# A change to a kernel

A Trainium2 kernel in raw Bass. Each change is traced through the code before it is run; then its result is given, and at the end why.

## The inputs

From the reference program:

~~~python
D_MODEL = 1024
BATCH = 1
SEQ = 256
DEPTH = 1
POOL_WIDTH = D_MODEL // 2
POOL_GROUPS = 4
POOL_GROUP_DIM = POOL_WIDTH // POOL_GROUPS
POOL_WINDOWS = (2, 4, 8, 16)
N_HEADS = 8
HEAD_DIM = 64
ATTN_WIDTH = N_HEADS * HEAD_DIM
ROT_DIM = HEAD_DIM // 4
ROPE_THETA = 500000.0
IDX_HEADS = 8
IDX_DIM = 64
TOPK_MAX = 256
Q_BLOCK = 128
N_BRANCH = 2
D_FF = 2816
CONV_WIDTH = 3
EPS = 1e-6
IN_SPLITS = (POOL_WIDTH, ATTN_WIDTH, ATTN_WIDTH, ATTN_WIDTH,
             IDX_HEADS * IDX_DIM, IDX_DIM, IDX_HEADS, N_BRANCH * D_MODEL)
D_IN = POOL_WIDTH + 3 * ATTN_WIDTH + IDX_HEADS * IDX_DIM + IDX_DIM + IDX_HEADS + N_BRANCH * D_MODEL
DEPTH_2 = 2
CTX_LEN = 256
GRID_W = 64
N_HEADS_2 = D_MODEL // HEAD_DIM
CONV_CH = D_MODEL // 2
FOURIER_CH = D_MODEL // 2
FOURIER_GROUP = 64
WIN_ROWS = 8
WIN_COLS = 16
D_FF_2 = 4 * D_MODEL
N_MOD = 6
_drawn_inputs = setup_inputs
def setup_inputs(seed=0):
    out = dict(first_inputs(seed))
    for name, value in second_inputs(seed + 1).items():
        if name != "x":
            out[name + "_2"] = value
    return out
def setup_inputs(seed=0):
    import zlib
    import numpy as np
    out = dict(_drawn_inputs(seed))
    spreads = {}
    factors = {'conv_b': 3.897,
     'norm_mix_g_2': 5.655,
     'norm_mlp_g_2': 37.856,
     'na_q_g_2': 200.0,
     'na_k_g_2': 200.0,
     'na_rpb_2': 200.0,
     'ctx_2': 8.0,
     'c_ctx_2': 8.0,
     'na_w_qkv_2': 8.0,
     'na_w_out_2': 8.0}
    for name, (base, spread) in spreads.items():
        noise = np.random.default_rng([zlib.crc32(name.encode()), seed]).standard_normal(out[name].shape)
        drawn = base * np.exp(spread * noise) if base else spread * noise
        out[name] = __import__('jax').numpy.asarray(drawn.astype(out[name].dtype))
    for name, factor in factors.items():
        out[name] = (out[name] * factor).astype(out[name].dtype)
    return out
~~~

## The kernel

This version passes the check below. Parts that the changes do not touch are left out, as marked.

~~~python
import numpy as np
import concourse.bass as bass
from concourse import mybir
P = 128
D = 1024
EPS = 1e-6
BIG = -3.0e38
GONE = -3.4e38
DFF1 = 2816
IN_CHUNKS = 38
WEIGHTS = {
    "w_in": (8, IN_CHUNKS), "pool_w": (1, 4), "w_pool": (4, 8), "w_attn": (4, 8), "w_out": (8, 8),
    "w_up": (8, 44), "w_down": (22, 8),
    "ab_in": (8, 16), "ab_out": (8, 8), "na_in": (8, 24), "na_out": (8, 8),
    "w1_0a": (8, 16), "w1_0b": (8, 16), "w2_0a": (16, 8), "w2_0b": (16, 8), "w1_1": (8, 32), "w2_1": (32, 8),
# ... lines 16 to 28 left out
N_CONSTS = _columns(CONSTS, [
    ("ones", 128), ("ident", 128), ("perm", 128), ("rope_c", 256), ("rope_s", 256), ("causal", 128),
    ("rcnt", 64), ("blocks", 128)])
N_SEQS = _columns(SEQS, [("cs64", 256), ("c_seq", 512), ("s_seq", 512)])
# ... lines 33 to 42 stand in the diff
BANK_READ = {"w_in": "win", "pool_w": "mix_x", "w_pool": "yp", "w_attn": "ya", "w_out": "wout_r", "w_up": "up_conv",
             "w_down": "down_r", "ab_in": "ab", "ab_out": "about_r", "w1_0a": "r0a", "w2_0a": "d0a_r",
             "w1_0b": "r0b", "w2_0b": "d0b_r", "na_in": "na", "na_out": "nao_r", "w1_1": "r1", "w2_1": "d1_r"}
NRAW, NHI = 9, 4
def weight_plan():
    plan, n = [], 0
    for name in ORDER:
        for _ in range(ADA_BEFORE.get(name, 0)):
            plan.append(("ada", n))
            n += 1
        kt, nt = WEIGHTS[name]
        for u in range(-(-kt * nt // 8)):
            plan.append((name, u))
            first, upto = ADA_AFTER.get(name, (0, 0))
            if u > first and (u - first) % 2 and n < upto:
                plan += [("ada", n), ("ada", n + 1)]
# ... lines 59 to 61 left out
PLAN = weight_plan()
UNIT = {key: i for i, key in enumerate(PLAN)}
SPLIT = [i for i, (name, _) in enumerate(PLAN) if name != "ada"]
SPLIT_AT = {PLAN[i]: s for s, i in enumerate(SPLIT)}
# ... lines 66 to 80 left out
def before(name):
    return range(UNIT[name, 0] - ADA_BEFORE.get(name, 0), UNIT[name, 0])
def split_places():
    hi, lo, n_hi, n_lo = {}, {}, 1, 0
    for i, (name, _) in enumerate(PLAN):
        later = [s for s, at in enumerate(SPLIT) if at >= i][:3 if name == "ada" else 4]
        upto = min(later[-1] + 1 if later else len(SPLIT), sum(at < i + NRAW for at in SPLIT))
        hi[i] = range(n_hi, max(n_hi, upto))
        n_hi = max(n_hi, upto)
        ahead = max(n_hi - 1, sum(at <= i for at in SPLIT))
        lo[i] = range(n_lo, max(n_lo, ahead))
        n_lo = max(n_lo, ahead)
    return hi, lo
def mm_counts():
    unit_done, chunk_done, n = {}, {}, 0
    for i, (name, u) in enumerate(PLAN):
        if name == "ada":
# ... lines 98 to 106 left out
            if unit_end:
                unit_done[i] = n
# ... lines 109 to 114 stand in the diff
    return CHUNK_DONE[name, WEIGHTS[name][1] - 1]
IN_TURN = {
# ... lines 117 to 126 left out
    "square_sum": [("n0_sum", 1), ("n1_sum", 1), ("nc_sum", 1), ("nx_sum", 1), ("ng_sum", 1), ("m0_sum", 1), ("na_sum", 1),
# ... lines 128 to 140 left out
class Waits:
    def __init__(self, eng):
        self.eng, self.met = eng, {}
    def wait_ge(self, signal, n):
        n += signal.base
        if n > self.met.get(signal.stem, 0):
            self.eng.wait_ge(signal.sem, n)
            self.met[signal.stem] = n
class Signal:
    def __init__(self, stem, sem, base=0):
        self.stem, self.sem, self.base, self.n = stem, sem, base, 0
# ... lines 152 to 154 left out
class Signals:
    def __init__(self, nc):
        self.nc, self.made = nc, {}
        for stem, turns in IN_TURN.items():
            sem, base = nc.alloc_semaphore("s_" + stem), 0
# ... lines 160 to 173 left out
def launch_program(nc, dram, out):
# ... lines 175 to 178 left out
    MUL, ADD, SUB, MAXOP, MINOP = ALU.mult, ALU.add, ALU.subtract, ALU.max, ALU.min
    S = Signals(nc)
# ... lines 181 to 187 left out
    raw = [sb(f"raw{i}", 1024) for i in range(NRAW)]
    wlo = [sb(f"wlo{i}", 1024, f32r, at=base + 4096 * i) for i in range(NRAW)]
    whi = [sb(f"whi{i}", 1024, f32r) for i in range(NHI)]
    R = sb("R", 8 * 512).rearrange("p (c t) -> p c t", c=8)
# ... lines 192 to 200 left out
    ada = sb("ada", 2 * 96).rearrange("p (l v c) -> p l v c", l=2, v=2)
# ... lines 202 to 207 left out
    sq = [sb(f"sq{i}", 512) for i in range(2)]
# ... lines 209 to 212 left out
    ssum = sb("ssum", 512)
# ... lines 214 to 217 left out
    ps = [nc.alloc_psum_tensor(f"ps{i}", [P, 512], f32)[:, :] for i in range(8)]
# ... lines 219 to 221 left out
    def const(name, i=0, n=None):
        at, m = CONSTS[name]
        n = m if n is None else n
        return con[:, at + i:at + i + n]
# ... lines 226 to 230 left out
    LEFT, RIGHT, WHOLE = slice(0, 256), slice(256, 512), slice(0, 512)
    def plain(ap):
        return ap.bitcast(f32)
# ... lines 234 to 301 left out
    def sync_program(e):
        w = Waits(e)
        def load(i):
            name, u = PLAN[i]
            cols = dram[name].shape[2]
            if i >= NRAW:
                w.wait_ge(S("mm"), UNIT_DONE[i - NRAW])
# ... lines 309 to 311 left out
            e.dma_start(raw[i % NRAW][:, :cols], dram[name][u]).then_inc(S(f"load{i % NRAW}").sem, 16)
        def load_bias(h):
            w.wait_ge(S("mm"), end_of("w2_0b"))
# ... lines 315 to 342 left out
    def tensor_program(e):
        w = Waits(e)
        bank6 = [None]
        def linear(name, T, acts, hi_ready, lo_ready, first=None, during=None, following=None, midway=None,
# ... lines 347 to 349 left out
            for n in range(begin, nt):
                T_, acts_, hi_, lo_ = first if n < early else (T, acts, hi_ready, lo_ready)
# ... lines 352 to 354 left out
                if g >= 3:
                    signal, count = bank_left(*CHUNKS[g - 3])
                    w.wait_ge(S(signal), count)
                for k in range(kt):
                    blk = n * kt + k
                    s = SPLIT_AT[name, blk // 8]
                    c = blk % 8 * 128
                    w_hi = whi[s % NHI][:, c:c + 128]
                    w_lo = wlo[SPLIT[s] % NRAW][:, c:c + 128]
                    ah, al = acts_(k)
                    ah, al = ah[:, :Tn], al[:, :Tn]
                    last = k == kt - 1
                    end = blk % 8 == 7
                    w.wait_ge(S("whi"), s + 1)
# ... lines 369 to 375 stand in the diff
                                lo_(x)
                                m = e.matmul(o, whi[s % NHI][:, 128 * x:128 * x + 128], acts_(x)[1][:, :Tn],
                                             start=False, stop=x == 7)
                            m.then_inc(S("mm").sem, 1)
# ... lines 380 to 386 stand in the diff
                    if last and during:
                        during(n)
                    if midway and k == kt // 2 - 1:
# ... lines 390 to 395 stand in the diff
            return wait
        def ready_low(v_signal, p_signal, per):
# ... lines 398 to 406 left out
        def ada_unit(i):
            iu = UNIT["ada", i]
            l, quad, k, pair = i // 48, i // 16 % 3, i // 2 % 8, i % 2
            slot = iu % NRAW
            w.wait_ge(S(f"load{slot}"), 16 * (iu // NRAW + 1))
# ... lines 412 to 414 left out
            for j in range(2):
                q = 32 * (2 * pair + j)
                m = e.matmul(ps[7][q:q + 32, :], cond[:, k, :], raw[slot][:, 512 * j:512 * j + 512],
                             start=k == 0, stop=k == 7)
            m.then_inc(S("mm").sem, 1)
        def ada_following(name, u):
            i = UNIT[name, u] + 1
# ... lines 422 to 429 stand in the diff
            w.wait_ge(S("ada_copy"), quad + 1)
            free6()
# ... lines 432 to 435 left out
        def written(name, n):
            if (name, n) in ADA_WRITTEN:
                ada_turned(ADA_WRITTEN[name, n])
        def row_sum(bank, total, last, part_signal, part, square_signal, square, done):
            w.wait_ge(S(part_signal), part)
# ... lines 441 to 456 stand in the diff
                m = e.matmul(ps[5][:, k], const("ones"), ssum[:, k], start=True, stop=True)
            m.then_inc(S(st + "_row").sem, 1)
        w.wait_ge(S("ones"), 16)
        for h in range(2):
            w.wait_ge(S("squares"), h + 1)
            for c in range(4):
                m = e.matmul(ps[4][:, :256], const("ones"), squares[h][:, 256 * c:256 * c + 256],
                             start=h == 0 and c == 0, stop=h == 1 and c == 3)
        m.then_inc(S("n0_sum").sem, 1)
        def index_heads(b, first):
            nk = 128 * (b + 1)
            for h in range(first, first + 4):
# ... lines 469 to 503 left out
        def during_in(n):
            m = n - 1
            if m in ROPE:
# ... lines 507 to 510 left out
                e.matmul(ps[6][:, :256], const("perm"), tmp[j % 2][:, :256], start=True, stop=True).then_inc(S("rope_mm").sem, 1)
# ... lines 512 to 526 left out
            written("w_in", n)
        def after_in(u):
# ... lines 529 to 533 left out
            ada_following("w_in", u)
        linear("w_in", 256, lambda k: (Ahi[:, k], Alo[:, k]), ready("n0_hi"), ready("n0_lo"), during=during_in,
               following=after_in, first=(256, lambda k: (E_hi[:, k], E_lo[:, k]), ready("e0_hi"), ready("e0_lo")))
        s = SPLIT_AT["pool_w", 0]
        w_hi, w_lo = whi[s % NHI], wlo[SPLIT[s] % NRAW]
        for n in range(4):
            g = CHUNK_AT["pool_w", n]
            o = ps[g % 3][:, :256]
            signal, count = bank_left(*CHUNKS[g - 3])
            w.wait_ge(S(signal), count)
            w.wait_ge(S("whi"), s + 1)
            w.wait_ge(S("B_hi"), n + 1)
# ... lines 546 to 552 stand in the diff
        linear("w_out", 256, lambda k: (Ahi[:, k], Alo[:, k]), ready("Z_hi"), ready("Z_lo"),
               following=lambda u: ada_following("w_out", u))
        def during_up(n):
            if n == 0:
                row_sum(ps[4][:, :256], ssum[:, :256], sq[1][:, :256], "n1_part", 6, "n1_sq", 8, "n1_sum")
            written("w_up", n)
        linear("w_up", 256, lambda k: (Ahi[:, k], Alo[:, k]), ready("n1_hi"), ready("n1_lo"), during=during_up,
               following=lambda u: ada_following("w_up", u),
               first=(256, lambda k: (E_hi[:, k], E_lo[:, k]), ready("e1_hi"), ready("e1_lo")))
# ... lines 562 to 564 left out
        linear("w_down", 256, lambda k: Hc(k, 256), ready("H_hi"), ready("H_lo"), following=after_down)
        row_sum(ps[5][:, :256], ssum[:, :256], sq[0][:, :256], "nx_part", 6, "nx_sq", 8, "nx_sum")
        w.wait_ge(S("nc_v"), 1)
        row_sum(ps[4][:, :256], ssum_g, sq[1][:, :256], "ng_part", 6, "ng_sq", 8, "ng_sum")
# ... lines 569 to 589 left out
        ada_before("ab_in")
        linear("ab_in", 512, lambda k: (Ahi[:, k], Alo[:, k]), n2_hi, n2_lo, during=during_ab,
               following=lambda u: ada_following("ab_in", u))
# ... lines 593 to 604 left out
        def C_lo(k):
            w.wait_ge(S("C_lo" if k < 4 else "D_lo"), k % 4 + 1)
# ... lines 607 to 622 stand in the diff
                w.wait_ge(S("na_bank"), b - 1)
            else:
                w.wait_ge(S("na_t"), 16)
            return ps[4 + b % 2]
        def head_sum(j, src, T, n):
            w.wait_ge(S("na"), n + 1)
            o = turn_bank("norm", j)[:, :T]
            e.matmul(o, const("blocks"), src, start=True, stop=True).then_inc(S("hn_sum").sem, 1)
# ... lines 631 to 661 left out
        def during_na(n):
            m = n - 1
            if 0 <= m < 24:
# ... lines 665 to 667 left out
                else:
                    w.wait_ge(S("na"), m + 1)
# ... lines 670 to 674 left out
            written("na_in", n)
# ... lines 676 to 683 left out
        linear("na_in", lambda n: 256 if NA_CHUNKS[n][0] == "q" else 512, lambda k: (Ahi[:, k], Alo[:, k]), ready("na_hi", 2),
               ready_low("na_lo", "na_lp", 2), during=during_na, midway=lambda n: after_na(n - 1))
        def out_part(n, pairs):
            g, s = CHUNK_AT["na_out", n], SPLIT_AT["na_out", n]
            o = ps[g % 3][:, :256]
            signal, count = bank_left(*CHUNKS[g - 3])
            w.wait_ge(S(signal), count)
            w.wait_ge(S("whi"), s + 1)
            w.wait_ge(S("wlo"), s + 1)
            for k in pairs:
                w_hi = whi[s % NHI][:, 128 * k:128 * k + 128]
                w_lo = wlo[SPLIT[s] % NRAW][:, 128 * k:128 * k + 128]
                w.wait_ge(S("O2_hi"), k + 1)
                e.matmul(o, w_hi, Ohi[:, k], start=k == 0, stop=False)
# ... lines 698 to 700 left out
                if k == 7:
                    m.then_inc(S("mm").sem, 1)
# ... lines 703 to 723 left out
        linear("w1_1", 256, lambda k: (Ahi[:, k], Alo[:, k]), ready("m1_hi"), ready("m1_lo"), during=during_1,
               first=(258, lambda k: (Ehi[:, k], Elo[:, k]), e2_hi, e2_lo))
        linear("w2_1", 256, lambda k: Hc(k, 256), ready("h1_hi"), ready("h1_lo"))
    def scalar_program(e):
        w = Waits(e)
        def hi(s):
            i = SPLIT[s]
            cols = dram[PLAN[i][0]].shape[2]
            w.wait_ge(S(f"load{i % NRAW}"), 16 * (i // NRAW + 1))
            if s >= NHI:
                w.wait_ge(S("mm"), UNIT_DONE[SPLIT[s - NHI]])
            e.activation(whi[s % NHI][:, :cols], raw[i % NRAW][:, :cols], ACT.Copy).then_inc(S("whi").sem, 1)
        def his(i):
            for s in HI_AT[i]:
                hi(s)
        def product(name, n):
            w.wait_ge(S("mm"), CHUNK_DONE[name, n])
# ... lines 741 to 743 left out
        def square(st, src, into, scale=None):
            kw = {} if scale is None else {"scale": scale}
            e.activation(into, src, ACT.Square, **kw).then_inc(S(st + "_sq").sem, 1)
# ... lines 747 to 752 left out
        def shifted_hi(st, c, x, cols, layer, which, count):
            for i, q in enumerate(range(cols.start // 256, cols.stop // 256)):
                w.wait_ge(S(st + "_t"), count + i + 1)
                e.activation(Ahi[:, c, half(q)], x[:, half(i)], ACT.Identity,
                             bias=ada[:, layer, q, 24 * which + c:24 * which + c + 1]).then_inc(S(st + "_hi").sem, 1)
        e.dma_start(const("ones"), dram["consts"][:, 0:128]).then_inc(S("ones").sem, 16)
# ... lines 759 to 790 left out
        for what, i in walk("w_in"):
# ... lines 792 to 836 left out
        w.wait_ge(S("mm"), end_of("w_in"))
# ... lines 838 to 840 left out
        for what, i in walk("pool_w"):
# ... lines 842 to 848 left out
        w.wait_ge(S("mm"), end_of("pool_w"))
# ... lines 850 to 856 left out
        w.wait_ge(S("mm"), end_of("w_attn"))
# ... lines 858 to 867 left out
        for what, i in walk("w_out"):
# ... lines 869 to 892 left out
        for what, i in walk("w_up"):
# ... lines 894 to 926 left out
        def square_down(c):
            w.wait_ge(S("down_r"), c + 1)
            if c >= 2:
                w.wait_ge(S("nx_part"), c - 1)
                w.wait_ge(S("ng_part"), c - 1)
            square("nx", R[:, c, LEFT], ssum[:, :256] if c == 0 else sq[0][:, :256])
            square("ng", R[:, c, LEFT], ssum_g if c == 0 else sq[1][:, :256], param("g_fin", c))
        nc_x = [tmp[i] for i in range(5)]
        def context_step(u):
# ... lines 936 to 942 left out
            if 7 <= u <= 14:
                c = u - 7
                w.wait_ge(S("nc_t"), c + 1)
                e.activation(Ahi[:, c, RIGHT], nc_x[c % 5][:, :256], ACT.Identity,
                             bias=ada[:, 0, 1, c:c + 1]).then_inc(S("nc_hi").sem, 1)
# ... lines 948 to 955 stand in the diff
        square_down(7)
        w.wait_ge(S("ng_v"), 1)
        e.activation(X[0][:, 0:256], X[0][:, 0:256], ACT.Sqrt).then_inc(S("ng_r").sem, 1)
# ... lines 959 to 968 stand in the diff
            if what == "ada":
                his(i)
            if what == "chunk":
                c = i % 4
                if i < 8:
                    e.activation((F if i < 4 else AX_)[:, c], product("ab_in", i), ACT.Copy).then_inc(S("ab").sem, 1)
# ... lines 975 to 979 left out
        w.wait_ge(S("mm"), end_of("ab_in"))
# ... lines 981 to 986 left out
        def square_whole(st, made, c):
            w.wait_ge(S(made), 2 * c + 2)
            if c >= 3:
                w.wait_ge(S(st + "_part"), c - 2)
            square(st, R[:, c], ssum if c == 0 else sq[c % 2])
# ... lines 992 to 998 stand in the diff
                    square_whole("m0", "about_r", i - 1)
                if i == 6:
                    e.preload_act_table(ACT.Sqrt)
                if i == 7:
# ... lines 1003 to 1008 stand in the diff
            kw = {} if bias is None else {"bias": bias}
            e.activation(m, o, ACT.Relu, **kw).then_inc(S(r).sem, 1)
        def hidden_hi(st, n, T):
            w.wait_ge(S(st + "_sq"), n + 1)
            e.activation(Hc(n, T)[0], tmp[n % 5][:, :T], ACT.Copy).then_inc(S(st + "_hi").sem, 1)
        for x in "ab":
            name, down = "w1_0" + x, "w2_0" + x
            for i in before(name):
                his(i)
            for what, i in walk(name):
                if what == "unit":
                    his(UNIT[name, i])
                if what == "ada":
                    his(i)
                if what == "chunk":
                    if i:
                        if x == "b" and i == 1:
                            w.wait_ge(S("mm"), end_of("w2_0a"))
# ... lines 1027 to 1032 left out
            for what, i in walk(down):
                if what == "unit":
                    his(UNIT[down, i])
                if what == "chunk" and x == "b":
                    if i:
                        square_whole("na", "d0b_r", i - 1)
                    if i == 6:
                        e.preload_act_table(ACT.Sqrt)
        square_whole("na", "d0b_r", 7)
        e.preload_act_table_set("natural_log_exp_and_others")
        w.wait_ge(S("na_v"), 1)
# ... lines 1044 to 1050 stand in the diff
            w.wait_ge(S("na_bank"), turn2["norm", j] + 1)
            if j >= 2:
# ... lines 1053 to 1072 left out
        def after_na(u):
            turned, scores, values = attend2(u)
            if values is not None:
                out2_hi(values)
            if turned:
# ... lines 1078 to 1085 stand in the diff
                his(UNIT["na_in", i])
            if what == "chunk":
# ... lines 1088 to 1092 left out
                o = product("na_in", n)
                if norm2(n):
                    j, dst, T = norm2(n)
                    sqr = sq[j % 2]
# ... lines 1097 to 1101 left out
                    e.activation(sqr[:, :T], o[:, :T], ACT.Square).then_inc(S("na").sem, 1)
                else:
                    if c:
                        w.wait_ge(S("v2_tr"), c)
                    e.activation(tmp[4], o, ACT.Copy).then_inc(S("na").sem, 1)
# ... lines 1107 to 1111 left out
        w.wait_ge(S("mm"), end_of("na_in"))
        w.wait_ge(S("pv2"), 8)
        for x in (256, 257):
            e.activation(Ehi[:, :, x], ada[:, 1, 0, 24:32], ACT.Copy).then_inc(S("e2_shift").sem, 1)
# ... lines 1116 to 1122 left out
        for what, i in walk("na_out"):
# ... lines 1124 to 1134 left out
        def shifted_m1(c):
            w.wait_ge(S("m1_t"), c + 1)
            e.activation(Ahi[:, c, LEFT], m1_x[c % 3][:, :256], ACT.Identity,
                         bias=ada[:, 1, 0, 24 + c:25 + c]).then_inc(S("m1_hi").sem, 1)
        for what, i in walk("w1_1"):
            if what == "unit":
                his(UNIT["w1_1", i])
            if what == "chunk":
# ... lines 1143 to 1157 left out
                else:
                    if n >= 5:
                        w.wait_ge(S("h1_lo"), n - 4)
                    relu_up("r1", product("w1_1", n)[:, :256], tmp[n % 5][:, :256])
        hidden_hi("h1", 31, 256)
        for what, i in walk("w2_1"):
            if what == "unit":
                his(UNIT["w2_1", i])
    def vector_program(e):
        w = Waits(e)
        own = S("v_step")
        def lo(s):
            i = SPLIT[s]
            cols = dram[PLAN[i][0]].shape[2]
            w.wait_ge(S("whi"), s + 1)
            e.tensor_tensor(wlo[i % NRAW][:, :cols], raw[i % NRAW][:, :cols], plain(whi[s % NHI][:, :cols]),
# ... lines 1174 to 1180 stand in the diff
        def early_lo(st, hi, into, c, cols, gain):
            w.wait_ge(S(st + "_hi"), c + 1)
            e.scalar_tensor_tensor(into[:, c, :256], R[:, c, cols], gain, plain(hi[:, c, :256]), MUL, SUB).then_inc(S(st + "_lo").sem, 1)
        def mean_inverse(st, r, total):
            w.wait_ge(S(st + "_sum"), 1)
            e.tensor_scalar(r, total, 1.0 / D, EPS, MUL, ADD).then_inc(own.sem, own.up())
# ... lines 1187 to 1193 left out
        def normed_lo(st, c, x, gain):
            w.wait_ge(S(st + "_t"), c + 1)
            w.wait_ge(S(st + "_hi"), c + 1)
            e.scalar_tensor_tensor(Alo[:, c, LEFT], x, gain, plain(Ahi[:, c, LEFT]), MUL, SUB).then_inc(S(st + "_lo").sem, 1)
        def rescaled(st, name, n, r, T=256):
# ... lines 1199 to 1201 left out
        def ada_copied(quad):
            w.wait_ge(S("mm"), UNIT_DONE[UNIT["ada", 16 * quad + 15]])
# ... lines 1204 to 1222 left out
        def ada_place(i):
            los(i)
            if PLAN[i][1] % 16 == 15:
                ada_copied(PLAN[i][1] // 16)
# ... lines 1227 to 1229 left out
        for h in range(2):
            w.wait_ge(S(f"x{h}"), 16)
            src = R[:, 4 * h:4 * h + 4, LEFT]
            e.tensor_tensor(squares[h].rearrange("p (c t) -> p c t", c=4), src, src, MUL).then_inc(S("squares").sem, 1)
# ... lines 1234 to 1250 left out
        def index_largest(b, first):
# ... lines 1252 to 1254 left out
            if first == 0:
                w.wait_ge(S("idx_acc"), 8 * b + 8)
                w.wait_ge(S("con"), 16)
                e.tensor_tensor(score[:, b, diag], score[:, b, diag], const("causal"), ADD).then_inc(own.sem, own.up())
# ... lines 1259 to 1263 left out
        def index_mask(b):
# ... lines 1265 to 1269 left out
            e.tensor_tensor(mask[:, b, diag], mask[:, b, diag], const("causal"), MINOP).then_inc(S("mask").sem, 1)
# ... lines 1271 to 1302 left out
        for what, i in walk("w_in"):
            if what == "unit":
                los(UNIT["w_in", i])
            if what == "chunk":
# ... lines 1307 to 1321 left out
                if m in ROPE:
# ... lines 1323 to 1327 left out
                    e.tensor_tensor(tmp[2 + j % 2][:, :256], ps[6][:, :256], const("rope_s"), MUL).then_inc(S("rope_s").sem, 1)
# ... lines 1329 to 1346 left out
        for what, i in walk("w_pool"):
# ... lines 1348 to 1354 left out
        for what, i in walk("w_attn"):
# ... lines 1356 to 1364 left out
        for c in range(8):
            w.wait_ge(S("Z_hi"), c + 1)
            w.wait_ge(S("z2"), c + 1)
            e.scalar_tensor_tensor(Alo[:, c, LEFT], z2[:, c], 0.5, plain(Ahi[:, c, LEFT]), MUL, SUB).then_inc(S("Z_lo").sem, 1)
        for what, i in walk("w_out"):
# ... lines 1370 to 1388 left out
        for what, i in walk("w_up"):
# ... lines 1390 to 1414 left out
        def context_lo(c):
            w.wait_ge(S("nc_hi"), c + 1)
            w.wait_ge(S("nc_t"), c + 1)
            e.scalar_tensor_tensor(Alo[:, c, RIGHT], nc_x[c % 5][:, :256], ada[:, 0, 1, c:c + 1], plain(Ahi[:, c, RIGHT]),
                                   ADD, SUB).then_inc(S("nc_lo").sem, 1)
# ... lines 1420 to 1434 left out
        for what, i in walk("w_down"):
# ... lines 1436 to 1453 left out
        def n2_lo(c):
            w.wait_ge(S("n2_hi"), c + 1)
            w.wait_ge(S("n2_t"), c + 1)
            e.scalar_tensor_tensor(Alo[:, c, LEFT], tmp[c % 5][:, :256], ada[:, 0, 0, c:c + 1], plain(Ahi[:, c, LEFT]),
                                   ADD, SUB).then_inc(S("n2_lo").sem, 1)
        for c in range(8):
# ... lines 1460 to 1462 left out
            e.scalar_tensor_tensor(tmp[c % 5][:, :256], R[:, c, LEFT], GF[:, c:c + 1], r12, MUL, MUL).then_inc(S("n2_t").sem, 1)
            if c >= 4:
# ... lines 1465 to 1477 stand in the diff
            if what == "chunk":
                n, c = i, i % 4
# ... lines 1480 to 1484 left out
                written("ab_in", n)
                if 8 <= n < 12:
                    w.wait_ge(S("ab"), n - 3)
                    e.tensor_tensor(Zc[:, c], product("ab_in", n), AX_[:, c], MUL).then_inc(S("ab_v").sem, 1)
# ... lines 1489 to 1495 left out
                if n >= 12:
                    w.wait_ge(own, own.n)
                    e.tensor_tensor(cv[:, c], product("ab_in", n), cv[:, c], MUL).then_inc(S("ab_v").sem, 1)
            if what == "ada":
                ada_place(i)
# ... lines 1501 to 1506 left out
        def gated(name, made, layer, which, n, T, dest):
            o = product(name, n)
            for q in range(T // 256):
                gate = ada[:, layer, q, 24 * which + 16 + n:24 * which + 17 + n]
                e.scalar_tensor_tensor(R[:, n, half(q)], o[:, half(q)], gate, R[:, n, half(q)], MUL, ADD).then_inc(S(made).sem, 1)
        w.wait_ge(S("xout"), 8)
        for what, i in walk("ab_out"):
            if what == "unit":
# ... lines 1515 to 1521 stand in the diff
            m = column[:, 0:4]
# ... lines 1523 to 1526 left out
        def spread(st, r_signal, count):
            for j in range(4):
                k = slice(128 * j, 128 * j + 128)
                w.wait_ge(S(r_signal), count)
                e.tensor_scalar(ssum[:, k], ident, column[:, 4 + j:5 + j], None, MUL, ALU.bypass).then_inc(S(st + "_diag").sem, 1)
        def shifted_lo(st, c, x, layer, which):
            if c in (1, 3, 5):
                return
            for q in range(2):
                w.wait_ge(S(st + "_hi"), 2 * c + q + 1)
                w.wait_ge(S(st + "_t"), 2 * c + q + 1)
                e.scalar_tensor_tensor(Alo[:, c, half(q)], x[:, half(q)], ada[:, layer, q, 24 * which + c:24 * which + c + 1],
                                       plain(Ahi[:, c, half(q)]), ADD, SUB).then_inc(S(st + "_lo").sem, 1)
# ... lines 1540 to 1552 left out
                if c >= 4:
                    shifted_lo(st, c - 4, tmp[(c - 4) % 5], layer, which)
# ... lines 1555 to 1560 stand in the diff
        for x in "ab":
            name, down = "w1_0" + x, "w2_0" + x
            for i in before(name):
                ada_place(i)
            for what, i in walk(name):
                if what == "unit":
                    los(UNIT[name, i])
                if what == "chunk":
                    written(name, i)
                if what == "ada":
                    ada_place(i)
            for what, i in walk(down):
                if what == "unit":
                    los(UNIT[down, i])
                if what == "chunk":
                    gated(down, f"d0{x}_r", 0, 1, i, 512, None)
        column_mean("na")
# ... lines 1578 to 1583 left out
            w.wait_ge(own, own.n)
        e.tensor_scalar(m, m, -0.5, 1.5, MUL, ADD).then_inc(own.sem, own.up())
# ... lines 1586 to 1594 stand in the diff
            if j >= 2:
                w.wait_ge(S("hn_rr"), j - 1)
# ... lines 1597 to 1659 left out
        for what, i in walk("na_in"):
# ... lines 1661 to 1671 left out
        for x in (256, 257):
            w.wait_ge(S("e2_shift"), x - 255)
            e.tensor_tensor(Elo[:, :, x], ada[:, 1, 0, 24:32], plain(Ehi[:, :, x]), SUB).then_inc(S("e2_shift_lo").sem, 1)
        w.wait_ge(S("gain2"), 4)
        for what, i in walk("na_out"):
# ... lines 1677 to 1686 left out
        def m1_lo(c):
            w.wait_ge(S("m1_hi"), c + 1)
            w.wait_ge(S("m1_t"), c + 1)
            e.scalar_tensor_tensor(Alo[:, c, LEFT], m1_x[c % 3][:, :256], ada[:, 1, 0, 24 + c:25 + c], plain(Ahi[:, c, LEFT]),
                                   ADD, SUB).then_inc(S("m1_lo").sem, 1)
# ... lines 1692 to 1701 left out
        for what, i in walk("w1_1"):
            if what == "unit":
                los(UNIT["w1_1", i])
            if what == "chunk":
# ... lines 1706 to 1708 left out
                if n < 3:
                    o = product("w1_1", n)
# ... lines 1711 to 1713 left out
                    rescaled("m1", "w1_1", n, rst[:, LEFT])
                    m1_steps(*((0, 4), (4, 10), (0, 0))[n])
        for what, i in walk("w2_1"):
            if what == "unit":
                los(UNIT["w2_1", i])
            if what == "chunk":
                gated("w2_1", "d1_r", 1, 1, i, 256, None)
    def gpsimd_program(e):
        w = Waits(e)
# ... lines 1723 to 1728 stand in the diff
        def part(st, total, x, c):
            w.wait_ge(S(st + "_sq"), c + 1)
            if c > 1:
# ... lines 1732 to 1737 stand in the diff
        def pool_group(n):
            width = 2 << n
            w.wait_ge(S("win"), n + 1)
            src, step, j = upad[:, n], 1, 0
            while step < width:
                dst = ptmp[:, j]
                w.wait_ge(own, own.n)
                e.tensor_tensor(dst[:, 16:272], src[:, 16:272], src[:, 16 - step:272 - step], ADD).then_inc(own.sem, own.up())
                src, step, j = dst, step * 2, 1 - j
            w.wait_ge(own, own.n)
            e.tensor_scalar(pooled[:, n], src[:, 16:272], 1.0 / width, 1.0, MUL, MUL).then_inc(own.sem, own.up())
            w.wait_ge(own, own.n)
            w.wait_ge(S("con"), 16)
            e.tensor_tensor(pooled[:, n, 0:16], src[:, 16:32], const("rcnt", 16 * n, 16), MUL).then_inc(own.sem, own.up())
            w.wait_ge(own, own.n)
            e.tensor_tensor(pooled[:, n], pooled[:, n], upad[:, n, 16:272], SUB).then_inc(S("pooled").sem, 1)
# ... lines 1754 to 1763 left out
        for what, i in walk("w_in"):
            if what == "chunk":
                n, m = i, i - 1
                if m in ROPE:
# ... lines 1768 to 1772 left out
                    e.tensor_tensor(x, x, const("rope_c"), MUL).then_inc(own.sem, own.up())
# ... lines 1774 to 1787 left out
            minus_hi("mix_lo", Alo[:, 4 + n, LEFT], tmp[n][:, :256], Ahi[:, 4 + n, LEFT])
        for g in range(4):
# ... lines 1790 to 1795 stand in the diff
            w.wait_ge(S("up_conv"), 2 * c + 2)
            e.tensor_tensor(b, b, a, MUL).then_inc(S("up_ab").sem, 1)
            w.wait_ge(S("up_ab"), c + 1)
            w.wait_ge(S("H_hi"), c + 1)
            hi, lo = Hc(c, 256)
            minus_hi("H_lo", lo, b, hi)
        parts("nc", ssum_c, lambda c: X[0][:, half(c % 2)])
        for c in range(1, 7):
            part("nx", ssum[:, :256], sq[0][:, :256], c)
            part("ng", ssum_g, sq[1][:, :256], c)
# ... lines 1806 to 1811 left out
        parts("m0", ssum, lambda c: sq[c % 2])
        def shifted_lo(st, layer, which):
            for c in (1, 3, 5):
                for q in range(2):
                    x = tmp[c % 5][:, half(q)]
                    w.wait_ge(S(st + "_hi"), 2 * c + q + 1)
                    e.tensor_tensor(x, x, plain(Ahi[:, c, half(q)]), SUB).then_inc(own.sem, own.up())
# ... lines 1819 to 1821 left out
        def hidden(st, nt, T, ramp):
            for n in range(nt + 1):
# ... lines 1824 to 1826 left out
                if n < nt:
                    x = tmp[n % 5][:, :T]
                    w.wait_ge(S(ramp), n + 1)
                    e.tensor_tensor(x, x, x, MUL).then_inc(S(st + "_sq").sem, 1)
# ... lines 1831 to 1861 left out
        for what, i in walk("na_in"):
            if what == "chunk" and norm2(i - 1):
                j, _, T = norm2(i - 1)
                head_newton(j, T)
            if what == "after":
                after_na(i)
# ... lines 1868 to 1873 stand in the diff
        def _(eng):
            sync_program(eng)
# ... lines 1876 to 1948 left out
def kernel(**inputs):
# ... lines 1950 to 1952 left out
    w_in = a["w_in"][0]
    cuts = np.cumsum([512, 512, 512, 512, 512, 64, 8])
    pool, q, k, v, iq, ik, iw, gates = np.split(w_in, cuts, axis=1)
    w_in = np.concatenate([pool, iq, ik, ik, iw, np.zeros((D, 120), np.float32), q, k, v, gates], axis=1)
# ... lines 1957 to 1996 left out
~~~

## The check

Each version is built for the chip and then run in the instruction-level simulator with its race detector on. The run must end, and the outputs must be finite and agree with the reference within bounds. A version can fail by a data race, a semaphore race, a deadlock, NaN or inf, wrong values, a read of memory that it has not written, or a refusal by the build. The simulator fills memory that was never written with NaN and refuses most reads of bytes that still belong to an earlier tile.

## Change 1, to the kernel above

~~~diff
--- before.py
+++ after.py
@@ -33,10 +33,10 @@
 ORDER = ["w_in", "pool_w", "w_pool", "w_attn", "w_out", "w_up", "w_down", "ab_in", "ab_out", "w1_0a", "w2_0a",
          "w1_0b", "w2_0b", "na_in", "na_out", "w1_1", "w2_1"]
 ADA_STEPS = 96
-ADA_BEFORE = {"ab_in": 4, "w1_0a": 6, "na_in": 6}
-ADA_AFTER = {"w_in": (16, 48), "w_out": (0, 48), "w_up": (0, 48), "ab_in": (0, 90), "ab_out": (2, 90),
-             "w1_0a": (0, 90)}
-ADA_WRITTEN = {("w_in", 34): 0, ("w_up", 4): 1, ("w_up", 20): 2, ("ab_in", 14): 3, ("w1_0a", 2): 4, ("na_in", 2): 5}
+ADA_BEFORE = {"ab_in": 6, "w1_0a": 6, "na_in": 8}
+ADA_AFTER = {"w_in": (16, 48), "w_out": (0, 48), "w_up": (2, 48), "ab_in": (0, 88), "ab_out": (4, 88),
+             "w1_0a": (0, 88)}
+ADA_WRITTEN = {("w_in", 34): 0, ("w_up", 6): 1, ("w_up", 22): 2, ("ab_in", 14): 3, ("w1_0a", 2): 4, ("na_in", 2): 5}
 EARLY = {"w_in": 3, "w_up": 4, "w1_1": 3}
 NA_CHUNKS = [(x[0], int(x[1])) for x in ("k0 q0 v0 k1 q1 k2 q2 v1 k3 q3 k4 q4 v2 k5 q5 v3 k6 q6 v4 k7 q7 v5 v6 v7").split()]
 NA_AT = {key: n for n, key in enumerate(NA_CHUNKS)}
@@ -109,6 +109,10 @@
     return unit_done, chunk_done
 UNIT_DONE, CHUNK_DONE = mm_counts()
 HI_AT, LO_AT = split_places()
+LOW_BY_POOL = [SPLIT_AT[key] for key in (("w_in", 2), ("w_in", 3), ("w_up", 2), ("w_up", 3), ("w1_1", 2), ("w1_1", 3),
+                                         ("w1_1", 4))]
+LOW = {s: ("wlo_p", LOW_BY_POOL.index(s) + 1) if s in LOW_BY_POOL else ("wlo", s + 1 - sum(p < s for p in LOW_BY_POOL))
+       for s in range(len(SPLIT))}
 CHUNKS = [(name, n) for name in ORDER for n in range(WEIGHTS[name][1])]
 CHUNK_AT = {key: g for g, key in enumerate(CHUNKS)}
 def end_of(name):
@@ -369,7 +373,7 @@
                     hi_(k)
                     e.matmul(o, w_hi, ah, start=k == 0, stop=False)
                     if kt == 8 and n == early:
-                        w.wait_ge(S("wlo"), s + 1)
+                        low_ready(s)
                         e.matmul(o, w_lo, ah, start=False, stop=False)
                         if last:
                             for x in range(8):
@@ -380,7 +384,7 @@
                     else:
                         lo_(k)
                         e.matmul(o, w_hi, al, start=False, stop=False)
-                        w.wait_ge(S("wlo"), s + 1)
+                        low_ready(s)
                         m = e.matmul(o, w_lo, ah, start=False, stop=last)
                         if last or end:
                             m.then_inc(S("mm").sem, 1)
@@ -390,6 +394,9 @@
                         midway(n)
                     if end and following:
                         following(blk // 8)
+        def low_ready(s):
+            signal, count = LOW[s]
+            w.wait_ge(S(signal), count)
         def ready(signal, per=1, base=0):
             def wait(k):
                 w.wait_ge(S(signal), base + per * (k + 1))
@@ -422,8 +429,8 @@
             while PLAN[i][0] == "ada" and i not in before(next_stage(name)):
                 ada_unit(PLAN[i][1])
                 i += 1
-        def ada_before(name):
-            for i in before(name):
+        def ada_before(name, first=0, upto=None):
+            for i in before(name)[first:upto]:
                 ada_unit(PLAN[i][1])
         def ada_turned(quad):
             ada_small = tmp[5]
@@ -441,16 +448,13 @@
             e.matmul(bank, const("ones"), total, start=True, stop=False)
             w.wait_ge(S(square_signal), square)
             e.matmul(bank, const("ones"), last, start=False, stop=True).then_inc(S(done).sem, 1)
-        def column_sums(st, last):
-            for j in range(8):
-                src = ssum if j < 4 else last
-                if j == 0:
-                    w.wait_ge(S(st + "_part"), 6)
-                if j == 4:
-                    w.wait_ge(S(st + "_sq"), 8)
-                k = slice(128 * (j % 4), 128 * (j % 4) + 128)
-                m = e.matmul(ps[4][:, j:j + 1], src[:, k], const("ones", 0, 1), start=True, stop=True)
-            m.then_inc(S(st + "_sum").sem, 1)
+        def column_sums(st, total, columns, signal, count):
+            w.wait_ge(S(st + signal), count)
+            for j in range(4):
+                m = e.matmul(ps[4][:, columns + j:columns + j + 1], total[:, 128 * j:128 * j + 128], const("ones", 0, 1),
+                             start=True, stop=True)
+            return m
+        def column_rows(st):
             for j in range(4):
                 k = slice(128 * j, 128 * j + 128)
                 w.wait_ge(S(st + "_diag"), j + 1)
@@ -546,7 +550,7 @@
             e.matmul(o, w_hi[:, 128 * n:128 * n + 128], Ahi[:, n, :256], start=True, stop=False)
             w.wait_ge(S("B_lo"), n + 1)
             e.matmul(o, w_hi[:, 128 * n:128 * n + 128], Alo[:, n, :256], start=False, stop=False)
-            w.wait_ge(S("wlo"), s + 1)
+            low_ready(s)
             e.matmul(o, w_lo[:, 128 * n:128 * n + 128], Ahi[:, n, :256], start=False, stop=True).then_inc(S("mm").sem, 1)
         linear("w_pool", 256, lambda k: (Ahi[:, 4 + k], Alo[:, 4 + k]), ready("mix_hi"), ready("mix_lo"))
         linear("w_attn", 256, lambda k: (Ahi[:, k], Alo[:, k]), ready("O_hi"), ready("O_lo"))
@@ -607,16 +611,24 @@
         linear("ab_out", 512, lambda k: (Ahi[:, k], Alo[:, k]), C_hi, C_lo,
                following=lambda u: ada_following("ab_out", u))
         w.wait_ge(S("D_x"), 4)
-        column_sums("m0", sq[1])
-        ada_before("w1_0a")
+        column_sums("m0", ssum, 0, "_part", 6)
+        column_sums("m0", sq[1], 4, "_sq", 8).then_inc(S("m0_sum").sem, 1)
+        ada_before("w1_0a", 0, 4)
+        column_rows("m0")
+        ada_before("w1_0a", 4)
         linear("w1_0a", 512, lambda k: (Ahi[:, k], Alo[:, k]), ready("m0_hi", 2), ready_low("m0_lo", "m0_lp", 2),
                during=lambda n: written("w1_0a", n), following=lambda u: ada_following("w1_0a", u))
         linear("w2_0a", 512, lambda k: Hc(k, 512), ready("h0a_hi"), ready("h0a_lo"))
         linear("w1_0b", 512, lambda k: (Ahi[:, k], Alo[:, k]), ready("m0_hi", 2), ready_low("m0_lo", "m0_lp", 2))
         linear("w2_0b", 512, lambda k: Hc(k, 512), ready("h0b_hi"), ready("h0b_lo"))
         w.wait_ge(S("m0_t"), 16)
-        column_sums("na", sq[1])
-        ada_before("na_in")
+        ada_before("na_in", 0, 2)
+        column_sums("na", ssum, 0, "_part", 6)
+        ada_before("na_in", 2, 4)
+        column_sums("na", sq[1], 4, "_sq", 8).then_inc(S("na_sum").sem, 1)
+        ada_before("na_in", 4, 6)
+        column_rows("na")
+        ada_before("na_in", 6)
         def turn_bank(what, j):
             b = turn2[what, j]
             if b >= 2:
@@ -948,8 +960,11 @@
         w.wait_ge(S("ctx"), 16)
         for what, i in walk("w_down"):
             if what == "unit":
-                his(UNIT["w_down", i])
-            if what == "chunk" and i:
+                if i == 20:
+                    square_down(6)
+                if i < 21:
+                    his(UNIT["w_down", i])
+            if what == "chunk" and 0 < i < 7:
                 square_down(i - 1)
             if what == "after":
                 context_step(i)
@@ -959,10 +974,11 @@
         for c in range(8):
             w.wait_ge(S("n2_t"), c + 1)
             e.activation(Ahi[:, c, LEFT], tmp[c % 5][:, :256], ACT.Identity, bias=ada[:, 0, 0, c:c + 1]).then_inc(S("n2_hi").sem, 1)
+        his(UNIT["w_down", 21])
+        for i in before("ab_in"):
+            his(i)
         w.wait_ge(S("nx_v"), 1)
         e.activation(ssum[:, :256], rst[:, LEFT], ACT.Sqrt).then_inc(S("nx_r").sem, 1)
-        for i in before("ab_in"):
-            his(i)
         for what, i in walk("ab_in"):
             if what == "unit":
                 his(UNIT["ab_in", i])
@@ -992,7 +1008,7 @@
         for what, i in walk("ab_out"):
             if what == "unit":
                 his(UNIT["ab_out", i])
-            if what == "ada":
+            if what == "ada" and i < UNIT["ab_out", 7]:
                 his(i)
             if what == "chunk":
                 if i:
@@ -1003,6 +1019,8 @@
                     square_whole("m0", "about_r", 7)
         w.wait_ge(S("m0_v"), 1)
         e.activation(column[:, 4:8], column[:, 0:4], ACT.Sqrt).then_inc(S("m0_r").sem, 1)
+        for i in range(UNIT["ab_out", 7] + 1, before("w1_0a")[0]):
+            his(i)
         for c in range(8):
             shifted_hi("m0", c, tmp[c % 5], WHOLE, 0, 1, 2 * c)
         def relu_up(r, o, m, bias=None):
@@ -1044,7 +1062,11 @@
         e.activation(column[:, 4:8], column[:, 0:4], ACT.Ln).then_inc(S("na_ln").sem, 1)
         w.wait_ge(S("na_ln"), 1)
         e.activation(column[:, 4:8], column[:, 4:8], ACT.Exp, scale=-0.5).then_inc(S("na_r").sem, 1)
+        w.wait_ge(S("mm"), end_of("w2_0b"))
+        his(before("na_in")[0])
         for c in range(8):
+            if c == 4:
+                his(before("na_in")[1])
             shifted_hi("na", c, tmp[c % 5], WHOLE, 1, 0, 2 * c)
         def head_root(j, T):
             m, r = tmp[j % 2][:, :T], tmp[2 + j % 2][:, :T]
@@ -1078,8 +1100,7 @@
                 turned2(*turned)
             if scores:
                 exp2(*scores)
-        w.wait_ge(S("mm"), end_of("w2_0b"))
-        for i in before("na_in"):
+        for i in before("na_in")[2:]:
             his(i)
         for what, i in walk("na_in"):
             if what == "unit":
@@ -1174,7 +1195,8 @@
                             SUB).then_inc(S("wlo").sem, 1)
         def los(i):
             for s in LO_AT[i]:
-                lo(s)
+                if s not in LOW_BY_POOL:
+                    lo(s)
         def product(name, n):
             w.wait_ge(S("mm"), CHUNK_DONE[name, n])
             return ps[CHUNK_AT[name, n] % 3]
@@ -1465,13 +1487,13 @@
                 n2_lo(c - 4)
         for c in range(4, 8):
             n2_lo(c)
+        for i in before("ab_in"):
+            ada_place(i)
         e.reciprocal(r1, r1).then_inc(S("nx_v").sem, 1)
         def final_norm(c):
             w.wait_ge(S("nx_r"), 1)
             w.wait_ge(S("n2_lo"), 8)
             e.scalar_tensor_tensor(R[:, c, LEFT], R[:, c, LEFT], param("g_fin", c), ssum[:, :256], MUL, MUL).then_inc(S("xout").sem, 1)
-        for i in before("ab_in"):
-            ada_place(i)
         for what, i in walk("ab_in"):
             if what == "unit":
                 los(UNIT["ab_in", i])
@@ -1515,7 +1537,7 @@
                 los(UNIT["ab_out", i])
             if what == "chunk":
                 gated("ab_out", "about_r", 0, 0, i, 512, None)
-            if what == "ada":
+            if what == "ada" and i < UNIT["ab_out", 7]:
                 ada_place(i)
         def column_mean(st):
             w.wait_ge(S(st + "_sum"), 1)
@@ -1555,6 +1577,8 @@
         column_mean("m0")
         e.reciprocal(column[:, 0:4], column[:, 0:4]).then_inc(S("m0_v").sem, 1)
         spread("m0", "m0_r", 1)
+        for i in range(UNIT["ab_out", 7] + 1, before("w1_0a")[0]):
+            ada_place(i)
         w.wait_ge(S("about_r"), 16)
         w.wait_ge(S("gain2"), 2)
         norm_whole("m0", 0, 1)
@@ -1586,9 +1610,11 @@
         w.wait_ge(own, own.n)
         e.tensor_tensor(r, r, m, MUL).then_inc(S("na_rr").sem, 1)
         spread("na", "na_rr", 1)
+        for i in before("na_in")[:2]:
+            ada_place(i)
         w.wait_ge(S("d0b_r"), 16)
         norm_whole("na", 1, 0)
-        for i in before("na_in"):
+        for i in before("na_in")[2:]:
             ada_place(i)
         def head_mean(j, T):
             w.wait_ge(S("hn_sum"), j + 1)
@@ -1723,6 +1749,11 @@
         own = S("p_step")
         def minus_hi(done, into, x, hi):
             e.tensor_tensor(into, x, plain(hi), SUB).then_inc(S(done).sem, 1)
+        def low(name, u):
+            s = SPLIT_AT[name, u]
+            i = SPLIT[s]
+            w.wait_ge(S("whi"), s + 1)
+            e.tensor_tensor(wlo[i % NRAW], raw[i % NRAW], plain(whi[s % NHI]), SUB).then_inc(S("wlo_p").sem, 1)
         def parts(st, total, squares_of):
             for c in range(1, 7):
                 part(st, total, squares_of(c), c)
@@ -1732,6 +1763,8 @@
                 w.wait_ge(S(st + "_part"), c - 1)
             e.tensor_tensor(total, total, x, ADD).then_inc(S(st + "_part").sem, 1)
         e.memset(cond, 0.0).then_inc(S("cond0").sem, 1)
+        low("w_in", 2)
+        low("w_in", 3)
         w.wait_ge(S("win"), 1)
         e.memset(upad[:, :, 0:16], 0.0).then_inc(own.sem, own.up())
         e.memset(ptmp[:, :, 0:16], 0.0).then_inc(own.sem, own.up())
@@ -1790,6 +1823,8 @@
             w.wait_ge(S("O_hi"), g + 1)
             minus_hi("O_lo", Alo[:, g, LEFT], oT[:, g], Ahi[:, g, LEFT])
         parts("n1", ssum[:, :256], lambda c: sq[c % 2][:, :256])
+        low("w_up", 2)
+        low("w_up", 3)
         for c in range(22):
             a, b = tmp[2 * c % 4][:, :256], tmp[(2 * c + 1) % 4][:, :256]
             w.wait_ge(S("up_silu"), c + 1)
@@ -1868,6 +1903,8 @@
         for u in range(24, LAST2 + 1):
             after_na(u)
         parts("m1", ssum[:, :256], lambda c: sq[c % 2][:, :256])
+        for u in (2, 3, 4):
+            low("w1_1", u)
         hidden("h1", 32, 256, "r1")
     with nc.Block() as block:
         @block.sync
~~~

### Trace

1. Hunks in order.
- ADA tables: which ada units go where, and which chunk has `written`.
- `LOW_BY_POOL`, `LOW`: seven split units get semaphore `wlo_p`; counts on `wlo` drop accordingly.
- `linear` (two places), pool_w: `S("wlo"), s + 1` becomes `low_ready(s)`; `low_ready` is defined.
- `ada_before` takes a slice; `column_sums` splits into sums (`ps[4]`) and `column_rows` (`ps[5]`), interleaved with ada units in `ps[7]`.
- ACT: `his` calls for w_down 21, ab_in, ab_out 7's ada and na_in are moved; `square_down(6)` is moved.
- DVE: `los` skips `LOW_BY_POOL`; `ada_place` calls are moved.
- Pool: new `low`, called for w_in 2, 3, w_up 2, 3 and w1_1 2, 3, 4. It writes `wlo`, reads `raw` and `whi`, increments `wlo_p`.

2. ADA plan by hand. w_in gives pairs at u = 17, 19, .., 37: 11 pairs, n = 22. w_out at u = 1, 3, 5, 7: n = 30. w_up, from u = 3: n = 48 after u = 19. Before ab_in 6: 54. ab_in at u = 1, .., 15: 70. ab_out at u = 5, 7: 74. Before w1_0a 6: 80. w1_0a at u = 1, 3, 5, 7: 88. Before na_in 8: 96, equal to `ADA_STEPS`. Quad 1 ends with unit 31, placed after w_up 3, and is written at chunk 6. Quad 2 ends with 47 after w_up 19, written at 22. Quad 3 ends with 63, inside ab_in after u = 9, written at 14. Quad 4 ends with 79, before w1_0a. Quad 5 ends with 95, before na_in. The tables are consistent.

3. ab_out's ada after unit 7: the walk handles `i < UNIT["ab_out", 7]`, and the new loops take `range(UNIT["ab_out", 7] + 1, before("w1_0a")[0])`, the two units of the u = 7 pair, on ACT and DVE alike. No place is dropped or repeated by these lines. In na_in, ACT takes `[0]`, `[1]`, `[2:]` and DVE `[:2]`, `[2:]`; complete.

4. New Pool instruction. `e.tensor_tensor(wlo[i % NRAW], raw[i % NRAW], plain(whi[s % NHI]), SUB)` has only SBUF operands, which the Trainium skill permits for GpSimd (its ban is on PSUM). Is `raw` loaded by then? The wait is `S("whi"), s + 1`; ACT's `hi(s)` itself waited on `load{slot}`, so the load comes first. wlo lies on raw's bytes (`at=base + 4096 * i`), the same in-place form that DVE uses. Each element is read and written at one address, each core on its own partitions.

5. Reuse of those bytes: `load(i)` waits `S("mm"), UNIT_DONE[i - NRAW]`, and the matmuls counted there come after `low_ready(s)`, which waits on `wlo_p`. `whi` reuse waits on the same `mm`. So Pool's reads precede both overwrites. Order within `wlo_p`: calls run w_in 2, 3, w_up 2, 3, w1_1 2, 3, 4, matching `LOW_BY_POOL.index(s) + 1`. Can Pool at its head stall on w_in 3? That is s = 3 < NHI, so `hi(3)` needs no `mm`; Pool proceeds.

6. The new counts on `wlo`. `LOW[s]` for a DVE unit is `s + 1 - sum(p < s for p in LOW_BY_POOL)`. DVE's `lo` still increments `wlo` once, now only for non-pool units. All readers of `wlo` must therefore use the reduced count. Readers printed: the two in `linear`, the one in pool_w (all changed), and `out_part` for na_out, which reads
`w.wait_ge(S("wlo"), s + 1)`.
Does any hunk reach it? The tensor-program hunks at 607 to 622 and then the next hunk at 948 (ACT) leave it outside. It stays `s + 1`.

7. Consequence with numbers. Let s0 = `SPLIT_AT["na_out", 0]`. ORDER puts w_in and w_up before na_out, and w1_1 after, so four pool units lie below s0. After DVE completes `lo(t)` for t in na_out, `wlo` stands at t + 1 - 4 = t - 3. `out_part(0, ...)` asks for s0 + 1, so t = s0 + 4 is needed: the low half of na_out unit 4. Does the earlier `met` skip the wait? `linear("na_in")` asked at most for s0 - 4 (its last unit s0 - 1 has count s0 - 4), below s0 + 1, so the wait is issued. `n += signal.base` moves all counts alike and does not make up four.

8. Can `lo(s0 + 4)` come while PE stands there? It waits `S("whi"), s0 + 5`, so ACT must have run `hi(s0 + 4)`. That has `if s >= NHI: w.wait_ge(S("mm"), UNIT_DONE[SPLIT[s - NHI]])` with NHI = 4: unit s0 must be done on PE. na_out is (8, 8): each unit of 8 blocks is one chunk, so unit s0 is chunk 0, whose `mm` comes from `out_part` at `if k == 7: m.then_inc(S("mm").sem, 1)`. The wait on `wlo` precedes every matmul of the call. PE waits for DVE, DVE for ACT, ACT for PE: a closed cycle.

9. Could another calling order of `out_part` break it? The calls are left out. But whichever chunk n is called first, PE waits for `wlo` s0 + n + 1, hence `lo(s0 + n + 4)` or later, hence by `whi` order `hi(s0 + 4)`, hence completion of chunk 0; no na_out matmul has yet been issued at that point, since every call begins with such a wait. For n >= 4 it is stricter still (unit 8 onward lies in w1_1). `mm_counts` is partly left out, but `UNIT_DONE` guards reuse of whi slots, so it cannot be met before the matmuls that read that slot. The cycle holds on every schedule.

10. Remaining places, briefly. `square_down(6)` moves to w_down unit 20 before that unit's `his`; its waits on `down_r` 7 belong to chunk 6's gating. w_down is (22, 8), so chunk 6 ends at block 153, inside unit 19; it needs nothing of unit 20, whose hi alone is held back. `his(21)` now follows the n2 work on ACT, while the w_down tail needs unit 21's hi for chunk 7 (blocks 154 to 175, so units 19 to 21). The hunk at 959 places it after the loop on `n2_t`. `square_down(7)` waits `down_r` 8, which needs chunk 7, which needs unit 21's blocks 168 to 175, which wait `whi` for unit 21. Unless an unprinted line issues it first, ACT would already stop there.

11. Checking step 10: `HI_AT[i]` runs ahead. `split_places` gives hi[i] a range reaching up to four split units from i (`later[:4]`), so `HI_AT` of unit 20 already includes w_down 21 and the following units where NRAW allows. Thus `his(UNIT["w_down", 21])` only adds a later ab_in hi, and the suspicion of a stop there is withdrawn.

12. column_sums: `m0` sums wait `m0_part` 6 and `m0_sq` 8 as formerly, with `m0_sum` on the last matmul; `column_rows` keeps `_diag` and `_row`. ada units write `ps[7]`, not `ps[4]` or `ps[5]`. Nothing met earlier is found here.

13. Weighing: the unaltered `wlo` count in `out_part` is certain on all schedules, since four increments have moved to `wlo_p`. The forecast is that PE stops at na_out's first chunk, with DVE and ACT stuck behind it. No earlier fault is found in the printed lines.

Verdict before the run: it deadlocks (chance of passing: 3 in 100).

### Result

The version deadlocked.

~~~text
DeadlockException: Deadlock detected!
simulate(): machine quiescent with 12 timeline(s) still parked — deadlock:
  Core 0: PE waits for DVE, DVE waits for PE.
  Core 0: PE is stuck at I-11670 (EventSemaphore, just before kernel.py:709): s_wlo (Sem200) is 232 and must be >= 234. DVE I-15893 (TensorTensor, kernel.py:1194) would add 1, but comes 21 instructions after I-15856, where DVE is stuck; 65 more instructions would add to it.
  Core 0: DVE is stuck at I-15856 (TensorCopy, kernel.py:1634): s_v2_tr (Sem194) is 7 and must be >= 8. PE I-11705 (Matmult, kernel.py:684) would add 1, but comes 23 instructions after I-11670, where PE is stuck.
  Core 0: SP is stuck at I-843 (DMACopy, kernel.py:316): s_mm (Sem134) is 346 and must be >= 347. PE I-11809 (Matmult, kernel.py:712) would add 1, but comes 112 instructions after I-11670, where PE is stuck; 71 more instructions would add to it.
  Core 0: PL is stuck at I-1841 (TensorTensor, kernel.py:1751): s_input_hi (Sem119) is 34 and must be >= 35. ACT I-3752 (Activation, kernel.py:1094) would add 1, but ACT is stuck at it; 1 more instruction would add to it.
  Core 0: ACT is stuck at I-3752 (Activation, kernel.py:1094): s_o2 (Sem196) is
~~~

## Trying a fix

Steps 6 to 9 found this fault: PE's `s_wlo` wait for 234 is the raw `s + 1` in `out_part`; `s_wlo` stands at 232. DVE, stuck on `s_v2_tr`, joins the cycle through PE. The reduced count from `LOW` must be used there, so `low_ready(s)` is right.

~~~diff
--- before.py
+++ after.py
@@ -702,5 +702,5 @@
             w.wait_ge(S(signal), count)
             w.wait_ge(S("whi"), s + 1)
-            w.wait_ge(S("wlo"), s + 1)
+            low_ready(s)
             for k in pairs:
                 w_hi = whi[s % NHI][:, 128 * k:128 * k + 128]
~~~

For the first na_out unit, split unit 233 by the table of weights, `low_ready(s)` asks for 230 on `wlo`, which 232 already meets, so PE can reach the matmul that feeds `s_v2_tr`. Each later na_out unit also gets its own count. What remains unproven is the tail: Pool's three w1_1 calls come after `parts("m1", ...)`, and an unprinted line there could hide a second stop. The printed waits show none. Chance of passing: 90 in 100.

The patched version passed the check.

The pass confirms that `low_ready(s)` in `out_part` cures the deadlock. No count is loosened: 230 is reached exactly when unit 233's low half is done, so no order is added and the change stays whole. The concern about an unprinted line near Pool's w1_1 calls did not come true in this run. The moved ada units and `his` calls are not proven one by one, and the patched version was not run on a chip.

## Why change 1 failed

A wait must not ask for increments that sit behind its own release, as the code and the message show. Before the change every split unit counted on `wlo`, so `s + 1` was exact in `out_part`. The Trainium skill's page on debugging hangs lists an unsatisfiable set of semaphore waits as a cause of hangs, so a chip would be expected to hang as well (not run).

The trace in hindsight. The forecast was right. Step 6 decided it, and step 7's arithmetic holds.

Step 8's cycle through ACT follows from the printed lines, but the run stopped earlier: DVE stood at a wait in left-out lines, so the cycle through ACT was not reached.

Step 10's "whose hi alone is held back" is false: the place of w_down unit 20 holds the hi of ab_in unit 0. Step 11's "`HI_AT` of unit 20 already includes w_down 21" is false too: `range(n_hi, ...)` gives only new units, and w_down 21 falls at the place of unit 18. Its withdrawal stands.

The patched version keeps the accesses and waits that steps 4, 5 and 12 judged, and the simulator accepted them.

To carry over. When some increments of a counting semaphore move to another one, check every wait on the old semaphore for the reduced count, including hand-written copies of a shared loop such as `out_part`.
